# A change to a kernel

A Trainium2 kernel in Tile. Each change is traced through the code before it is run; then its result is given, and at the end why.

## The inputs

From the reference program:

~~~python
D_MODEL = 1024
BATCH = 1
SEQ = 256
DEPTH = 1
N_MEM = 256
NORM_EPS = 1e-6
NEG_INF = -1e30
MIX_WIDTH = D_MODEL
MOBA_WIDTH = MIX_WIDTH // 2
RET_WIDTH = MIX_WIDTH - MOBA_WIDTH
MOBA_HEAD_DIM = 64
MOBA_HEADS = MOBA_WIDTH // MOBA_HEAD_DIM
MOBA_BLOCK = 256
MOBA_TOPK = 3
MOBA_Q_BLOCK = 32
ROPE_THETA = 500000.0
ROPE_DIM = MOBA_HEAD_DIM // 4
RET_HEADS = 4
RET_V_DIM = RET_WIDTH // RET_HEADS
RET_QK_DIM = RET_V_DIM // 2
RET_CHUNK = 128
RET_THETA = 10000.0
CROSS_HEADS = 4
CROSS_HEAD_DIM = D_MODEL // CROSS_HEADS
D_FF = -(-8 * D_MODEL // (3 * 256)) * 256
W_MQ = MOBA_WIDTH
W_MK = MOBA_WIDTH
W_MV = MOBA_WIDTH
W_RQ = RET_HEADS * RET_QK_DIM
W_RK = RET_HEADS * RET_QK_DIM
W_RV = RET_WIDTH
W_RG = RET_WIDTH
IN_PROJ_WIDTH = W_MQ + W_MK + W_MV + W_RQ + W_RK + W_RV + W_RG
kernel_name = "hymba_moba_retnet_sandwich_layer"
_drawn_inputs = setup_inputs
def setup_inputs(seed: int = 0) -> dict:
    key = jax.random.key(seed)
    ks = jax.random.split(key, 16)
    def w(k, shape, fan_in):
        return jax.random.normal(k, shape, jnp.float32) * (fan_in ** -0.5)
    def gain(k):
        return 1.0 + 0.05 * jax.random.normal(k, (DEPTH, D_MODEL), jnp.float32)
    return {
        "x": jax.random.normal(ks[0], (BATCH, SEQ, D_MODEL), jnp.float32),
        "mem": jax.random.normal(ks[1], (BATCH, N_MEM, D_MODEL), jnp.float32),
        "g_pre_mix": gain(ks[2]),
        "w_in": w(ks[3], (DEPTH, D_MODEL, IN_PROJ_WIDTH), D_MODEL),
        "w_out": w(ks[4], (DEPTH, MIX_WIDTH, D_MODEL), MIX_WIDTH),
        "g_post_mix": gain(ks[5]),
        "g_pre_cross": gain(ks[6]),
        "g_mem": gain(ks[7]),
        "w_cq": w(ks[8], (DEPTH, D_MODEL, D_MODEL), D_MODEL),
        "w_ckv": w(ks[9], (DEPTH, D_MODEL, 2 * D_MODEL), D_MODEL),
        "w_co": w(ks[10], (DEPTH, D_MODEL, D_MODEL), D_MODEL),
        "g_post_cross": gain(ks[11]),
        "g_pre_ffn": gain(ks[12]),
        "w_gate_up": w(ks[13], (DEPTH, D_MODEL, 2 * D_FF), D_MODEL),
        "w_down": w(ks[14], (DEPTH, D_FF, D_MODEL), D_FF),
        "g_post_ffn": gain(ks[15]),
    }
def setup_inputs(seed=0):
    import zlib
    import numpy as np
    out = dict(_drawn_inputs(seed))
    spreads = {}
    factors = {}
    for name, (base, spread) in spreads.items():
        noise = np.random.default_rng([zlib.crc32(name.encode()), seed]).standard_normal(out[name].shape)
        drawn = base * np.exp(spread * noise) if base else spread * noise
        out[name] = __import__('jax').numpy.asarray(drawn.astype(out[name].dtype))
    for name, factor in factors.items():
        out[name] = (out[name] * factor).astype(out[name].dtype)
    return out
~~~

## The kernel

This version passes the check below. Parts that the changes do not touch are left out, as marked.

~~~python
from contextlib import ExitStack
import concourse.bass as bass
import concourse.tile as tile
from concourse import mybir
from concourse._compat import with_exitstack
F32 = mybir.dt.float32
F32R = mybir.dt.float32r
BF16 = mybir.dt.bfloat16
AF = mybir.ActivationFunctionType
ALU = mybir.AluOpType
AX = mybir.AxisListType
P = 128
D = 1024
EPS = 1e-6
# ... lines 15 to 22 stand in the diff
ON_CHIP = (3, 4, 2, 1)
# ... lines 24 to 30 stand in the diff
ROW_TILES = tuple(int(what[1:]) for what in USE if what[0] == "r")
ROWS_AT = FFN_Q
SEVEN_AT = ROWS_AT + 2 * len(ROW_TILES)
DOWN_AT = SEVEN_AT + 8 * len(SEVEN)
WAIT = {
    "cpb0": 2, "cpb1": 1, "cpv0": 7, "cpv1": 1, "cu0": 3, "cu1": 4, "ex_c0": 2, "ex_c1": 1, "ex_m00": 0,
    "ex_m10": 0, "ex_m11": 5, "f0_0": 8, "f0_1": 5, "g_add": 1, "g_silu": 5, "gate0": 3, "gate1": 6,
    "gp1": 5, "gp2": 0, "k_add": 0, "k_hl": 3, "lag": 2, "ret": 9, "low": 6, "mq": 0, "mb": 0, "mrow": 4, "ms": 21, "mst": 5,
# ... lines 39 to 42 left out
    "xs": 11, "fg0": 4, "fg1": 0, "xw_cross0": 4, "xw_cross1": 3, "xw_mix0": 4, "xw_mix1": 0,
# ... lines 44 to 48 left out
def tile_hybrid_layer(
    ctx: ExitStack,
# ... lines 51 to 55 left out
    gpost: bass.AP,
    consts: bass.AP,
    weights: bass.AP,
    out: bass.AP,
):
# ... lines 61 to 68 stand in the diff
    pt4 = ctx.enter_context(tc.tile_pool(name="pt4", bufs=3))
    actp = ctx.enter_context(tc.tile_pool(name="actp", bufs=1))
    sm = ctx.enter_context(tc.tile_pool(name="sm", bufs=12))
    psS = ctx.enter_context(tc.tile_pool(name="psS", bufs=1, space=bass.MemoryType.PSUM))
    psB = ctx.enter_context(tc.tile_pool(name="psB", bufs=1, space=bass.MemoryType.PSUM))
    psC = ctx.enter_context(tc.tile_pool(name="psC", bufs=1, space=bass.MemoryType.PSUM))
    def tok(t):
        return slice(t * P, (t + 1) * P)
    def tmp2k(name):
        return t2k.tile([P, 512], F32, tag="t2k", name=name)
# ... lines 79 to 81 left out
    def accS(name, slot=None):
# ... lines 83 to 86 left out
    def accB(name, slot=None):
# ... lines 88 to 100 left out
    x_sb = cpool.tile([P, 2, D], F32, tag="x", name="x_sb")
    junk = cpool.tile([P, D], BF16, tag="junk", name="junk")
# ... lines 103 to 108 left out
    T = {}
    rstd = {}
    emitted = set()
    def need(*keys):
        missing = [k for k in keys if k not in emitted]
        assert not missing, missing
# ... lines 115 to 175 stand in the diff
            if plus is not None:
                nc.vector.tensor_tensor(out=raw, in0=raw, in1=sums[(g, plus)][:, part, :], op=ALU.add)
            if more is not None:
# ... lines 179 to 186 stand in the diff
            nc.vector.tensor_scalar(v[:, :n], ss0, EPS, None, op0=ALU.add)
        else:
            nc.vector.tensor_scalar(v[:, :n], ss0, ss1, EPS, op0=ALU.add, op1=ALU.add)
        r = cpool.tile([P, 8], F32, tag=f"r_{key}", name=f"r_{key}")
        nc.gpsimd.tensor_tensor(out=r[:, :n], in0=v[:, :n], in1=mhalf[:, :n], op=ALU.pow)
        rstd[key] = r
        return r
    def mean_square(dst, src, n):
        nc.scalar.activation(junk[:, :n], src, AF.Square, scale=1.0 / 32.0, accum_out=dst)
    def gain_split(name, g, src, k):
        dst, cols = T[name], slice(0, 256)
        emitted.update(((name, k, 0), (name, k, 1)))
        nc.scalar.activation(dst[:, 0, k, cols], src, AF.Copy, scale=gp[:, g, k:k + 1])
        nc.vector.scalar_tensor_tensor(dst[:, 1, k, cols], src, gp[:, g, k:k + 1], dst[:, 0, k, cols].bitcast(F32),
                                       op0=ALU.mult, op1=ALU.subtract)
    def split4(name, k0, t, c, n=4):
        dst = T[name][:, 0] if name == "fT" else T[name]
        nc.scalar.activation(dst[:, 0, k0:k0 + n, tok(t)], c[:, :n, :], AF.Copy)
        nc.vector.tensor_tensor(out=dst[:, 1, k0:k0 + n, tok(t)], in0=c[:, :n, :],
                                in1=dst[:, 0, k0:k0 + n, tok(t)].bitcast(F32), op=ALU.subtract)
        emitted.update((name, k, t) for k in range(k0, k0 + n))
    def evac(dst, acc, r):
        nc.scalar.activation(dst, acc, AF.Copy, scale=r)
    def row_rms(key):
# ... lines 211 to 214 left out
        nc.scalar.activation(T[f"R_{key}"], c[:, 0:2, :].rearrange("p t k -> p (t k)"), AF.Copy)
    active = []
    step_no = [0]
    resumed = [0]
    def spawn(gen, wait=0):
        active.append([step_no[0] + wait, gen])
    def run_side():
        for item in list(active):
            while item[0] <= step_no[0]:
                resumed[0] += 1
                try:
                    item[0] = step_no[0] + next(item[1])
                except StopIteration:
                    active.remove(item)
                    break
    def moba_qk(kind, t, acc):
        nat = tmp2k(f"nat_{kind}{t}")
        evac(nat, acc, rstd[f"x{t}"][:, 0:1])
        v = nat.rearrange("p (h d) -> p h d", h=8)
        tmp = tmp2k(f"rt_{kind}{t}")
# ... lines 235 to 242 left out
        nc.vector.tensor_tensor(out=v[:, :, 0:16], in0=rc, in1=rt, op=ALU.add)
        yield WAIT[f"rope_{kind}{t}"]
        c = accC(f"c_{kind}{t}")
        for j in range(4):
            nc.tensor.transpose(c[:, j, :], nat[:, j * P:(j + 1) * P], ident)
        nc.scalar.activation(T[f"{kind}T"][:, :, tok(t)], c, AF.Copy)
        emitted.add(f"{kind}{t}")
    def softmax_unit(key, n, keys, scale, fill, row=None, finish=None, after=None):
        hn = n // 2
        s = T.get(f"s_{key}") or [accS(f"s_{key}{b}") for b in range(2)]
# ... lines 253 to 255 left out
        sums = small(f"sum_{key}")
        rs = small(f"rs_{key}")
        p = p4.tile([P, D], F32, tag="p4", name=f"p_{key}")
# ... lines 259 to 292 left out
    def masked_banks(t, g):
# ... lines 294 to 297 left out
        one, two = [s.rearrange("p (h k) -> p h k", k=keys) for s in T[f"s_m{t}{g}"]]
# ... lines 299 to 301 left out
    def moba_unit(t, g, after=None):
# ... lines 303 to 343 left out
    def ret_qk(t, acc):
# ... lines 345 to 360 left out
        nc.scalar.activation(T["rkT"][:, :, tok(t)], c[:, 2:4, :], AF.Copy)
        emitted.add(f"rqk{t}")
    def ret_scores():
        need("rqk0", "rqk1")
        for kb in range(2):
# ... lines 366 to 368 left out
            for j in range(2):
                for e in range(2):
                    rows = slice(64 * e, 64 * e + 64)
                    nc.tensor.matmul(s[e][:, j * n:(j + 1) * n], T["rkT"][rows, j, tok(kb)],
                                     T["rqT"][rows, j, kb * P:256], start=True, stop=True)
            for e in range(2):
                if kb == 0 or e == 0:
                    buf = tmp2k(f"ra{kb}{e}")
# ... lines 377 to 382 left out
    def ret_out(t):
        need("rv0", f"rv{t}")
        o = accS(f"ro{t}")
        v = T["rv"]
        for h in range(4):
            dst = o[:, h * P:(h + 1) * P]
            nc.tensor.matmul(dst, T[f"ra0{h % 2}"][:, h // 2, tok(t)], v[:, 0, h * P:(h + 1) * P], start=True, stop=(t == 0),
                             skip_group_check=True)
            if t == 1:
                nc.tensor.matmul(dst, T[f"ra1{h % 2}"][:, h // 2, :], v[:, 1, h * P:(h + 1) * P], start=False, stop=True,
# ... lines 393 to 398 left out
        on = tmp2k(f"on{t}")
# ... lines 400 to 404 left out
    def ret_gate(t, acc):
        sg = tmp2k(f"rsg{t}")
        nc.scalar.activation(sg, acc, AF.Silu, scale=rstd[f"x{t}"][:, 0:1])
        on = T[f"ron{t}"]
# ... lines 409 to 415 left out
    sums_x = {}
    def load_gpost(i, wait=0):
        if wait:
            yield wait
        g = cpool.tile([P, D], F32, tag="gpost", name=f"gpost{i}")
        nc.sync.dma_start(g, gpost[i:i + 1, :].to_broadcast([P, D]))
        T["gpost"] = g
        yield 0
    def post_half(stage, t, half, acc):
        key = f"{stage}{t}"
        if key not in posts:
# ... lines 427 to 429 left out
        cg[half] = tmp2k(f"cg_{key}{half}")
        nc.vector.tensor_tensor(out=cg[half], in0=acc, in1=T["gpost"][:, half * 512:(half + 1) * 512], op=ALU.mult)
    def post_add(stage, t):
        ss, cg = posts.pop(f"{stage}{t}")
        r = inv_rms(f"p_{stage}{t}", ss[:, 0:1], ss[:, 1:2])
        for half in range(2):
            xs = x_sb[:, t, half * 512:(half + 1) * 512]
            nc.vector.scalar_tensor_tensor(xs, cg[half], r[:, 0:1], xs, op0=ALU.mult, op1=ALU.add)
    def post_and_pre(stage, t, g, dst_name, key):
        post_add(stage, t)
        yield WAIT[f"xa_{stage}{t}"]
        ss = small(f"ssx_{stage}{t}")
# ... lines 442 to 453 stand in the diff
                k = half * 4 + j
                nc.tensor.transpose(a[:, j * P:(j + 1) * P], src[:, k * P:(k + 1) * P], ident)
            for j in range(4):
                k = half * 4 + j
                nc.scalar.activation(dst[:, 0, k, tok(t)], a[:, j * P:(j + 1) * P], AF.Copy, scale=gp[:, g, k:k + 1])
            for j in range(4):
                k = half * 4 + j
# ... lines 461 to 467 stand in the diff
        if stage == "cross" and t == 1 and SEVEN:
            spawn(token_sums(), WAIT["ts"])
    def keep_tokens(t, half, g, a):
        for j in range(4):
            k = half * 4 + j
            if k % 2 == 0 and t == 0:
                sums_x[k // 2] = tmp2k(f"xs{k // 2}")
            nc.scalar.activation(sums_x[k // 2][:, (k % 2) * 256 + t * P:(k % 2) * 256 + t * P + P],
                                 a[:, j * P:(j + 1) * P], AF.Copy, scale=gp[:, g, k:k + 1])
        emitted.add(("xs", half, t))
        yield 0
    def tri(dst, a, b, start, stop):
        nc.tensor.matmul(dst, a[0], b[0], start=start, stop=False, skip_group_check=True)
        nc.tensor.matmul(dst, a[0], b[1], start=False, stop=False, skip_group_check=True)
        nc.tensor.matmul(dst, a[1], b[0], start=False, stop=stop, skip_group_check=True)
    def hi_lo(hi, lo, src):
        nc.scalar.activation(hi, src, AF.Copy)
        nc.vector.tensor_tensor(out=lo, in0=src, in1=hi.bitcast(F32), op=ALU.subtract)
    def half_tiles(name):
        return [pt4.tile([P, 4, 256], F32R, tag="pt4", name=f"{name}{i}") for i in range(2)]
    def cross_unit(t):
        def fill(s):
            qh, ql, kh, kl = T["cqh"], T["cql"], T["ckh"], T["ckl"]
            for h in range(4):
                for kk in range(2):
                    k = 2 * h + kk
                    tri(s[h // 2][:, (h % 2) * 256:(h % 2 + 1) * 256],
                        (qh[:, k, tok(t)], ql[k // 4][:, k % 4, tok(t)]), (kh[:, k, :], kl[:, k, :]), kk == 0, kk == 1)
                if h == 1:
                    yield WAIT[f"sc_c{t}"]
            emitted.add(f"cs{t}")
        def finish(b, src):
            if "pth" not in T:
                need("cs0", "cs1")
                T["pth"] = actp.tile([P, 8, 256], F32R, tag="ret", name="pth")
                T["ptl"] = half_tiles("ptl")
            hi_lo(T["pth"][:, 4 * b:4 * b + 4, tok(t)], T["ptl"][b][:, :, tok(t)], src)
            emitted.add(f"pc{t}{b}")
        return softmax_unit(f"c{t}", 4, 256, 0.0625, fill, rstd[f"x1{t}"], finish)
    def cross_pv(hp):
        need(f"pc0{hp}", f"pc1{hp}")
        for pair in range(2):
            a = accS(f"co{hp}{pair}").rearrange("p (j q) -> p j q", j=2)
            k0 = 4 * hp + 2 * pair
            h = k0 // 2
            for i in range(2):
                n = slice((k0 + i) * P, (k0 + i + 1) * P)
                for mb in range(2):
                    tri(a[:, i, :], (T["cvh"][:, mb, n], T["cvl"][:, mb, n]),
                        (T["pth"][:, 2 * h + mb, :], T["ptl"][hp][:, 2 * pair + mb, :]), mb == 0, mb == 1)
            hi_lo(T["oT"][:, 0, k0:k0 + 2, :], T["oT"][:, 1, k0:k0 + 2, :], a)
            emitted.update(("oT", k0 + i, t) for i in range(2) for t in range(2))
            if pair == 0:
                yield WAIT[f"cpb{hp}"]
    def ffn_gate_T(i, acc):
        buf = tmp2k(f"sg{i}")
        T[f"sg{i}"] = buf
        sg = buf[:, 0:256]
        nc.scalar.activation(sg, acc[:, 256:512], AF.Copy)
        yield WAIT["g_add"]
        nc.vector.tensor_tensor(out=sg, in0=acc[:, 0:256], in1=sg, op=ALU.add)
        yield WAIT["g_silu"]
        nc.scalar.activation(sg, sg, AF.Silu)
        emitted.add(f"sg{i}")
    def ffn_up_T(i, acc):
        buf = T.pop(f"sg{i}")
        f = buf[:, 256:512]
        nc.scalar.activation(f, acc[:, 256:512], AF.Copy)
        yield WAIT["u_add"]
        nc.vector.tensor_tensor(out=f, in0=acc[:, 0:256], in1=f, op=ALU.add)
        yield WAIT["u_mul"]
        need(f"sg{i}")
# ... lines 540 to 543 left out
        dst = T["f5"] if i >= 20 else T["fT"][:, (i // 4) % 2]
        hi_lo(dst[:, 0, i % 4, :], dst[:, 1, i % 4, :], f)
        emitted.update(("fT", i, t) for t in range(2))
        if i < 20:
            emitted.difference_update(("fT", i - 8, t) for t in range(2))
    def token_sums():
# ... lines 550 to 558 stand in the diff
                                    op=ALU.subtract)
            nc.vector.tensor_tensor(out=c[:, 256:384], in0=c[:, 128:256], in1=x[:, 0:P], op=ALU.subtract)
            nc.vector.tensor_tensor(out=c[:, 384:512], in0=c[:, 256:384], in1=x[:, 256:384], op=ALU.add)
            yield WAIT["ts0"]
            hi_lo(T["comb"][i][:, 0].rearrange("p c m -> p (c m)"), T["comb"][i][:, 1].rearrange("p c m -> p (c m)"), c)
            emitted.add(f"comb{i}")
            yield WAIT["ts1"]
    def token_operand(m, i):
        plain_k = {1: (2 * i, 0), 2: (2 * i + 1, 0), 4: (2 * i + 1, 1)}
        if m in plain_k:
            k, t = plain_k[m]
            return T["x2T"][:, 0, k, tok(t)], T["x2T"][:, 1, k, tok(t)]
        need(f"comb{i}")
        c = {7: 0, 5: 1, 6: 2, 3: 3}[m]
        return T["comb"][i][:, 0, c, :], T["comb"][i][:, 1, c, :]
    def f_store(g, t, f):
# ... lines 575 to 577 left out
        dst = T["fT"][:, g % 2]
        nc.scalar.activation(dst[:, 0, :, tok(t)], c, AF.Copy)
        nc.vector.tensor_tensor(out=dst[:, 1, :, tok(t)], in0=c, in1=dst[:, 0, :, tok(t)].bitcast(F32), op=ALU.subtract)
        emitted.update(("fT", 4 * g + i, t) for i in range(4))
        emitted.difference_update(("fT", 4 * g - 8 + i, t) for i in range(4))
    parts = {}
    def seven_done(g, m, acc):
        if m == 1:
            accs[(g, "Z")] = home_bank(g, "Z")
            nc.scalar.activation(accs[(g, "Z")], acc, AF.Copy)
        elif m in (5, 6):
            parts[(g, m)] = tmp2k(f"s{m}_{g}")
            nc.scalar.activation(parts[(g, m)], acc, AF.Copy)
        elif m == 2:
            parts[(g, 1)] = tmp2k(f"s1_{g}")
            nc.scalar.activation(parts[(g, 1)], acc, AF.Silu)
            emitted.add(("silu", g))
        elif m == 3:
            need(("silu", g))
            f = parts[(g, 6)]
            nc.vector.tensor_tensor(out=f, in0=acc, in1=f, op=ALU.subtract)
            nc.vector.tensor_tensor(out=f, in0=f, in1=parts[(g, 1)], op=ALU.mult)
            yield WAIT["s_t0"]
            f_store(g, 0, f)
        elif m == 7:
            nc.vector.tensor_tensor(out=parts[(g, 5)], in0=parts[(g, 5)], in1=acc, op=ALU.subtract)
        else:
            sg = tmp2k(f"sg1_{g}")
            nc.scalar.activation(sg, acc, AF.Silu)
            yield WAIT["s_mul"]
            nc.vector.tensor_tensor(out=sg, in0=parts[(g, 5)], in1=sg, op=ALU.mult)
# ... lines 609 to 611 left out
    def final(t, n):
        nc.sync.dma_start(out[tok(t), n], x_sb[:, t, n])
    def in_done(chunk, t, acc):
# ... lines 615 to 623 left out
        elif chunk == 3:
            evac(T["rv"][:, t, :], acc, rstd[f"x{t}"][:, 0:1])
            emitted.add(f"rv{t}")
# ... lines 627 to 631 left out
        else:
            evac(T["mv"][:, t, :], acc, rstd[f"x{t}"][:, 0:1])
            emitted.add(f"mv{t}")
# ... lines 635 to 674 left out
    def co_done(c, t, acc):
        post_half("cross", t, c, acc)
        if c == 1:
            spawn(post_and_pre("cross", t, 3, "x2T", "x2"))
            if t == 1:
                spawn(load_gpost(2, WAIT["gp2"]))
    def down_done(half, acc):
# ... lines 682 to 684 left out
        ss, cg = posts.pop("ffn0")
        mean_square(ss[:, 1:2], acc, 512)
        r = inv_rms("p_ffn0", ss[:, 0:1], ss[:, 1:2])
        cg[1] = tmp2k("cg_ffn01")
        nc.vector.tensor_tensor(out=cg[1], in0=acc, in1=T["gpost"][:, 512:1024], op=ALU.mult)
        for h in range(2):
            xs = x_sb[:, 0, h * 512:(h + 1) * 512]
            nc.vector.scalar_tensor_tensor(xs, cg[h], r[:, 0:1], xs, op0=ALU.mult, op1=ALU.add)
        for a, b in zip(FIRST_OUT, FIRST_OUT[1:]):
            final(0, slice(a, b))
    ends = []
    def last_done(a, b, src):
        if not ends:
            T["cg"] = p4.tile([P, D], F32, tag="p4", name="cg_ffn1")
            T["ss"] = small("ss_ffn1")
        ends.append(a)
# ... lines 701 to 705 left out
        if n == 2:
            T["ss_sum"] = small("ss_sum")
            nc.vector.tensor_tensor(out=T["ss_sum"][:, 0:1], in0=ss[:, 0:1], in1=ss[:, 1:2], op=ALU.add)
        if n == 3:
            for a, b in zip(LAST_OUT, LAST_OUT[1:]):
                xs = x_sb[:, 1, a:b]
                nc.vector.scalar_tensor_tensor(xs, cg[:, a:b], r[:, 0:1], xs, op0=ALU.mult, op1=ALU.add)
                final(1, slice(a, b))
    steps = []
    nq = [0]
    def col_steps(order, tiles, done, st, skip=0):
        count, seen = {}, {}
        for c, _ in order:
            count[c] = count.get(c, 0) + 1
        base = nq[0]
        nq[0] += len(order)
        seqs = [(i, t) for ts in tiles for i in range(len(order)) for t in ts]
        for i, t in seqs:
            c, kp = order[i]
            s = seen.get((c, t), 0)
# ... lines 726 to 728 left out
            steps.append(("col", base + i, t, st, kp, (c, t), s == 0, s + 1 == count[c], done))
    def row_steps(tiles, done, st):
        for i in tiles:
            for half in range(2):
                steps.append(("row", nq[0], half, st, i, done))
            nq[0] += 1
# ... lines 735 to 742 left out
    early = [(c, kp) for kp in range(4) for c in (0, 1)]
    for q in range(EARLY):
        for c in range(2):
            steps.append(("first", q, c))
            if q == 0 and c == 0:
                steps.append(("none", 0))
    col_steps(early, both, in_done, "xT", EARLY)
    for c in range(2, 6):
        col_steps(plain([c]), both, in_done, "xT")
    mark("out")
    for c in range(2):
        col_steps([(c, kp) for kp in (2, 3, 0, 1)], both, out_done, "mixT")
    mark("k")
    row_steps(range(8), k_done, "memT")
    mark("cq")
    row_steps(range(8), cq_done, "x1T")
# ... lines 759 to 764 stand in the diff
        return ffn_up_T(i - 100, acc) if i >= 100 else ffn_gate_T(i, acc)
    def add(q_item):
        items.append(q_item)
        return len(items) - 1
    def seven_items(g, w0):
        b = {"11": w0, "12": w0 + 2, "21": w0 + 4, "22": w0 + 6}
        one, two, three = HOMES[g][:3]
        held = HOMES[g][3] if three else None
        here = g in ON_CHIP
        plus = {1: three if held == "12" else None, 5: two if here else None, 6: three if held == "21" else None,
                3: three if held == "12" else None}
        more = {1: "12", 5: "22", 6: "21", 3: "12"}
        chain = {m: (kind, w, home, plus.get(m), None if plus.get(m) else more.get(m))
                 for m, kind, w, home in ((1, "first", "11", one), (3, "first", "22", two), (5, "sum", None, one),
                                          (6, "sum", None, one), (7, "sum", None, two), (4, "sum", None, one))}
        if held == "21":
            chain[2] = ("first", "21", three, None, None)
        if held == "12":
            for part in range(2):
                beside[(g, one, part)] = (three, b["12"] + part)
        made = {(2, part): ("w", b["21"] + part) for part in range(2)}
        for m, (kind, source, home, plus, more) in chain.items():
            for part in range(2):
                made[(m, part)] = (kind, b[source] + part if source else None, g, home, part, plus,
                                   None if more is None else b[more] + part, m)
        return made
    def seven_step(g, m, part, q):
        acc = {1: "X", 6: "X", 7: "X", 4: "X", 2: "Z", 5: "Y", 3: "Y"}[m]
        begin = part == 0 and m in (1, 5)
        steps.append(("seven", q, g, m, part, acc, begin))
    place = {}
    made = {g: seven_items(g, SEVEN_AT + 8 * n) for n, g in enumerate(SEVEN)}
    for what in SPLIT + [f"d{k}" for k in DOWN_END]:
        if what[0] == "r":
            w = ROWS_AT + 2 * ROW_TILES.index(int(what[1:]))
            place[what] = [add(("w", w + up)) for up in range(2)]
        elif what[0] == "d":
            place[what] = add(("w", DOWN_AT + int(what[1:])))
        else:
            place[what] = [add(made[int(what[0])][(int(what[2]), part)]) for part in range(2)]
    for what in USE:
        if what[0] == "r":
            for up in range(2):
                for half in range(2):
                    steps.append(("row", place[what][up], half, "x2T", int(what[1:]) + 100 * up, gu_done))
        elif what[0] == "d":
            k = int(what[1:])
            for t in range(2):
                steps.append(("down", place[what], t, k // 4, k % 4, (0, 1)))
        else:
            for part in range(2):
                seven_step(int(what[0]), int(what[2]), part, place[what][part])
    blocks = [(place[f"d{k}"], k) for k in DOWN_END]
    for q, k in blocks:
        steps.append(("down", q, 0, k // 4, k % 4, (0, 1)))
    for half, piece in ((1, (0, 256)), (0, (0, 512)), (1, (256, 512))):
        for q, k in blocks:
            steps.append(("down", q, 1, k // 4, k % 4, (half,), piece))
    NQ = len(items)
    for tag in ("qv", "kT", "ret"):
        used = [q for q, item in enumerate(items) if item[0] != "w" and tag in (item[3], item[5])]
        kept[tag] = used[0], used[-1]
    loads, last_read = {}, {}
    for q, item in enumerate(items):
        if item[0] == "w":
            continue
        kind, w, g, home, part, plus = item[:6]
        if kind == "first":
            firsts[q] = [(g, home, part, w)]
            if (g, home, part) in beside:
                firsts[q].append((g, beside[(g, home, part)][0], part, beside[(g, home, part)][1]))
            for key in firsts[q]:
                loads.setdefault(key[:2], []).append(key)
        for h in (home, plus):
            if h:
                last_read[(g, h)] = q
    if HOME_LOADS != "early":
        for home in ("kT", "qv", "ret"):
            users = [key for key in loads if key[1] == home]
            for a, b in zip(users, users[1:]):
                follows[b] = a
                released.setdefault(last_read[a], []).extend(sorted(loads[b], key=lambda k: k[2]))
    last_use, first_use = {}, {}
    for i, s in enumerate(steps):
        last_use[s[1]] = i
        first_use.setdefault(s[1], i)
    due = {NQ: len(steps)}
    for q in reversed(range(NQ)):
        due[q] = min(first_use[q], due[q + 1] - 1)
    after = {}
    for q, item in enumerate(items):
# ... lines 856 to 863 stand in the diff
    warm = accC("warm").rearrange("p j k -> p (j k)")
    def one(n):
        return nc.const_aps.tensor(1.0, [P, n], BF16)
    for _ in range(WARM):
        nc.tensor.matmul(warm, one(P), one(512), start=True, stop=True)
    qv = actp.tile([P, 2048], F32, tag="qv", name="qv")
    T["qT"] = qv[:, 0:1024].rearrange("p (j m) -> p j m", j=4)
    T["mv"] = qv[:, 1024:2048].rearrange("p (t d) -> p t d", t=2)
    kr = actp.tile([P, 2048], F32, tag="kT", name="kr")
    T["kT"] = kr[:, 0:1024].rearrange("p (j m) -> p j m", j=4)
    T["rqT"] = kr[:, 1024:1536].rearrange("p (j m) -> p j m", j=2)
    T["rkT"] = kr[:, 1536:2048].rearrange("p (j m) -> p j m", j=2)
    rvd = actp.tile([P, 2048], F32, tag="ret", name="rvd")
    T["rv"] = rvd[:, 0:1024].rearrange("p (t d) -> p t d", t=2)
# ... lines 878 to 895 stand in the diff
    def mem_stats():
        mn = []
        for t in range(2):
            m = pt4.tile([P, D], F32, tag="pt4", name=f"memn{t}")
            nc.sync.dma_start(m, mem[tok(t), :])
            mn.append(m)
# ... lines 902 to 904 left out
        for t in range(2):
            ss = small(f"ss_mem{t}")
            mean_square(ss[:, 0:1], mn[t], D)
# ... lines 908 to 910 left out
    def x_load():
        for t in range(2):
            nc.sync.dma_start(x_sb[:, t, :], x[tok(t), :])
        nc.sync.dma_start(cst[:, :C_DEC], consts[:, :C_DEC])
        yield 0
    def x_stats():
        for t in range(2):
            ss = small(f"ss_x{t}")
            mean_square(ss[:, 0:1], x_sb[:, t, :], D)
            inv_rms(f"x{t}", ss[:, 0:1])
        yield 0
    def mem_split():
        mr = [p4.tile([P, 4, 256], F32, tag="p4", name=f"mr{i}") for i in range(2)]
        for i in range(2):
            nc.sync.dma_start(mr[i], memT[:, 4 * i:4 * i + 4, :])
        yield 4
        st_tile("memT", "stA")
# ... lines 928 to 951 stand in the diff
        if i == starts["out"] - 2:
            spawn(mem_split(), 0)
        if i == starts["k"]:
            st_tile("x1T", "stB")
            T["ckh"] = actp.tile([P, 8, 256], F32R, tag="kT", name="ckh")
            T["ckl"] = actp.tile([P, 8, 256], F32R, tag="qv", name="ckl")
        if i == starts["cq"]:
            T["cqh"] = actp.tile([P, 8, 256], F32R, tag="ret", name="cqh")
# ... lines 960 to 966 stand in the diff
            T["fT"] = f
# ... lines 968 to 994 stand in the diff
        elif s[0] == "row":
            _, q, half, st, nt, done = s
            if half == 0:
                accs["row"] = accB(f"acc{i}", 1 + q % 2 if q >= FFN_Q else None)
            acc = accs["row"]
            if half == 0:
                need(*[(st, k, t) for k in range(8) for t in range(2)])
# ... lines 1002 to 1004 left out
            ops = [(k, 1) for k in wide] + [(k, 0) for k in narrow]
            if q % 2 and half == 0:
                ops = ops[2:] + ops[:2]
            for k, w in ops:
# ... lines 1009 to 1018 stand in the diff
        elif s[0] == "down":
            _, q, t, j, kk, halves = s[:6]
            c0, c1 = s[6] if len(s) > 6 else (0, 512)
            for half in halves:
                dk = (t, half)
                first = dk not in downs
                if first:
                    downs[dk] = accS(f"down{t}{half}")
                acc = downs[dk]
                last = 4 * j + kk == DOWN_END[-1]
# ... lines 1029 to 1036 stand in the diff
                nc.tensor.matmul(bank, fl, wh, start=False, stop=last, skip_group_check=True)
                if last and t:
                    last_done(half * 512 + c0, half * 512 + c1, bank)
                elif last:
                    down_done(half, acc)
        elif s[0] == "seven":
            _, q, g, m, part, name, begin = s
# ... lines 1044 to 1055 stand in the diff
        if i in opening:
            opening[i]()
        if i in late:
            spawn(late[i]())
        run_side()
        quiet = resumed[0] == 0
        resumed[0] = 0
# ... lines 1063 to 1069 stand in the diff
                near = due[q] - i <= (WAIT["near"] if i - split_at[q - 1] >= 2 else WAIT["now"])
            else:
# ... lines 1072 to 1077 stand in the diff
def _layout(inputs):
    import numpy as np
    a = {k: np.asarray(v) for k, v in inputs.items()}
    def cols(w, c0, order, n=512):
        return [w[kp * 256:(kp + 1) * 256, c0:c0 + n].reshape(2, P, n).transpose(1, 0, 2).reshape(P, 2 * n)
# ... lines 1083 to 1086 left out
    blocks += [w_in[k * P:(k + 1) * P, 0:D] for k in k4]
# ... lines 1088 to 1094 left out
    def rows(w, i):
        return [w[:, i * P:(i + 1) * P].reshape(8, P, P).transpose(1, 0, 2).reshape(P, D)]
# ... lines 1097 to 1102 left out
    for half in range(2):
# ... lines 1104 to 1109 left out
    def quarter(k_half, c0):
        ks = [2 * i + k_half for i in range(4)]
        return [np.concatenate([gu[k * P:(k + 1) * P, c0:c0 + 512] for k in ks[2 * b:2 * b + 2]], axis=1) for b in range(2)]
    def seven(j):
        return [b for k_half in range(2) for c0 in (512 * j, ff + 512 * j) for b in quarter(k_half, c0)]
# ... lines 1115 to 1118 left out
    weights = np.stack(blocks)
# ... lines 1120 to 1126 left out
    c[:, C_ID:C_ID + P] = np.eye(P, dtype=f4)
    i = np.arange(P)
    c[:, C_MASK + P:C_MASK + 2 * P] = np.where(i[None, :] <= i[:, None], 0.0, -1e30)
    pos = np.arange(256, dtype=f4)
    m_inv = np.power(f4(500000.0), -np.arange(8, dtype=f4) * f4(2.0) / f4(16)).astype(f4)
    r_inv = (f4(1.0) / np.power(f4(10000.0), np.linspace(0.0, 1.0, 32, dtype=f4))).astype(f4)
    for inv, oc, os_ in ((m_inv, C_MCOS, C_MSIN), (r_inv, C_RCOS, C_RSIN)):
        ang = pos[:, None] * inv[None, :]
        co, si = np.cos(ang), np.sin(ang)
        d = 2 * inv.shape[0]
        for t in range(2):
            rows = slice(t * P, (t + 1) * P)
            c[:, oc + t * d:oc + (t + 1) * d] = np.concatenate([co[rows], co[rows]], axis=1)
            c[:, os_ + t * d:os_ + (t + 1) * d] = np.concatenate([-si[rows], si[rows]], axis=1)
    diff = np.arange(256, dtype=np.float64)[None, :] - i[:, None]
# ... lines 1142 to 1145 left out
    return {
# ... lines 1147 to 1152 left out
        "weights": weights,
    }
def kernel(**inputs):
# ... lines 1156 to 1161 left out
    for name, v in _layout(inputs).items():
        arrays[f"in_{name}_dram"] = v
        args.append(nc.dram_tensor(f"in_{name}_dram", v.shape, _mybir.dt.from_np(v.dtype), kind="ExternalInput").ap())
    args.append(nc.dram_tensor("out_0_dram", (256, D), _mybir.dt.float32, kind="ExternalOutput").ap())
# ... lines 1166 to 1169 left out
~~~

## The check

Each version is built for the chip and then run in the instruction-level simulator with its race detector on. The run must end, and the outputs must be finite and agree with the reference within bounds. A version can fail by a data race, a semaphore race, a deadlock, NaN or inf, wrong values, a read of memory that it has not written, or a refusal by the build. The simulator fills memory that was never written with NaN and refuses most reads of bytes that still belong to an earlier tile. Tile gives a tile its slot at its first write; tiles of one tag take their slots in the order in which the code first writes them, while other ready work may be reordered; a deadlock over slots is found when the kernel is built. The race detector takes semaphore waits and drains, with what follows from them, as order. Queue order serves between TensorE's matmuls and transposes, except in the row-tile case below; on another engine it does not order a compute instruction's write after an earlier compute instruction's read, whatever the distance. It also counts as data races, when nothing orders them, two engines on one PSUM bank and 32-partition quadrant, reads included; two matmuls from different row tiles of one tiling mode into one bank and quadrant; and two Pool instructions in which different Q7 cores both read or both write the same 16 partitions, the cores being counted from each operand's start partition. A wait on an engine's compute instruction covers its earlier compute instructions. Most reads of SBUF or PSUM bytes last written under another tensor's name are refused, padding included.

## Change 1, to the kernel above

~~~diff
--- before.py
+++ after.py
@@ -15,8 +15,11 @@
 MOBA_HEADS = 8
 RET_HEADS = 4
 CROSS_HEADS = 4
-RING = 9
+PAGES = 24
 RAW = 6
+CO_HELD = (2, 3)
+PT_HELD = 1
+KEEP_X = 1
 FFN_Q = 64
 HOMES = {0: ('kT', 'qv', None, ''), 1: ('ret', 'qv', None, ''), 2: ('qv', 'kT', 'ret', '21'), 3: ('qv', 'kT', 'ret', '21'), 4: ('kT', 'qv', 'ret', '12')}
 SEVEN = tuple(HOMES)
@@ -24,7 +27,7 @@
 HOME_LOADS = "late-pool"
 USE = '0:1 1:1 0:2 1:2 r20 r21 0:5 0:6 0:3 0:7 0:4 d20 1:5 d0 1:6 d1 1:3 d2 d3 1:7 d21 1:4 2:1 d4 2:2 2:5 2:6 2:3 2:7 d5 2:4 3:1 d7 3:2 d9 d6 d8 3:5 3:6 3:3 3:7 d10 3:4 d11 d12 d13 d14 4:1 4:5 4:2 4:6 4:3 4:7 d15 4:4'.split()
 SPLIT = '0:1 1:1 0:2 1:2 r20 0:5 r21 0:6 0:3 0:7 0:4 d20 1:5 d0 1:6 d1 1:3 d2 d3 1:7 d21 1:4 2:1 2:2 d4 2:5 2:6 2:3 2:7 d5 2:4 3:2 3:1 d7 d6 d9 d8 3:5 3:3 3:6 3:7 3:4 d10 d12 d11 d14 d13 4:1 4:2 4:5 4:6 4:3 d15 4:7 4:4'.split()
-LEAD = 4
+LEAD = 12
 DOWN_END = (16, 17, 18, 19)
 FIRST_OUT = (0, 512, 768, 1024)
 LAST_OUT = (0, 768, 1024)
@@ -61,8 +64,7 @@
     nc = tc.nc
     ctx.enter_context(tc.manual_schedule())
     cpool = ctx.enter_context(tc.tile_pool(name="cpool", bufs=1))
-    hlp = ctx.enter_context(tc.tile_pool(name="hlp", bufs=RING))
-    rawp = ctx.enter_context(tc.tile_pool(name="rawp", bufs=RAW))
+    pagep = ctx.enter_context(tc.tile_pool(name="pagep", bufs=1))
     stp = ctx.enter_context(tc.tile_pool(name="stp", bufs=1))
     t2k = ctx.enter_context(tc.tile_pool(name="t2k", bufs=7))
     p4 = ctx.enter_context(tc.tile_pool(name="p4", bufs=2))
@@ -115,61 +117,84 @@
     def st_tile(name, tag):
         T[f"{name}_k"] = stp.tile([P, 8, 512], F32R, tag=tag, name=name)
         T[name] = T[f"{name}_k"].rearrange("p k (s m) -> p s k m", s=2)
-    raws, hls = {}, {}
+    hls, raws = {}, {}
     items = [("w", q) for q in range(FFN_Q)]
-    queue = []
+    queue, early, loaded = [], [], set()
     sums = {}
     def load_home(engine, g, home, part, w):
         if part == 0:
             sums[(g, home)] = actp.tile([P, 2, D], F32, tag=home, name=f"sum_{home}{g}")
         engine.dma_start(sums[(g, home)][:, part, :], weights[w])
-    def load_weight():
-        if not queue:
-            return
-        free = ("oT", 7, 1) in emitted
-        q = queue.pop(next(n for n, q in enumerate(queue) if free or items[q][0] == "w"))
-        kind, w = items[q][:2]
-        if kind == "w":
-            raws[q] = rawp.tile([P, D], F32, tag="raw", name=f"raw{q}")
-            nc.sync.dma_start(raws[q], weights[w])
-        else:
-            for key in firsts[q]:
-                if key[:2] not in follows:
-                    load_home(nc.sync, *key)
-            load_weight()
-    homes = {}
-    ringed = []
+        loaded.add((g, home, part))
+    slots, kept, loans, page_free = {}, {}, {}, {}
     split_at = {}
-    kept = {}
     beside = {}
     firsts, follows, released = {}, {}, {}
-    def free_home(q, i):
-        if len(ringed) < RING or last_use[ringed[-RING]] + WAIT["lag"] <= i:
-            return "hl"
+    def pages(i):
+        tags = [f"g{n}" for n in range(PAGES)]
+        tags = [tag for tag in tags if page_free.get(tag, -1) <= i]
+        return sorted(tags, key=lambda tag: page_free.get(tag, -1))
+    def take_page(name, dtype, tag, until):
+        page_free[tag] = until
+        return pagep.tile([P, D], dtype, tag=tag, name=name)
+    def free_slots(q, i):
+        tags = []
+        if CO_AT <= q < CO_AT + 8 and i >= starts["co"] - 1:
+            tags += [f"st{n}" for n, k in enumerate(CO_HELD) if q == CO_AT + k]
         if q >= FFN_Q and ("oT", 7, 1) in emitted:
-            for tag, (a, b) in kept.items():
-                if not a - WAIT["ret"] < q <= b and (tag not in homes or last_use[homes[tag]] + WAIT["lag"] <= i):
-                    return tag
-        return None
-    def split_weight(q, parts=1, home="hl"):
+            tags += [tag for tag, (a, b) in kept.items() if q > b or q <= a - WAIT["ret"] and not any(key[1] == tag for key in loaded)]
+        tags = [tag for tag in tags if tag not in slots or last_use[slots[tag]] + WAIT["lag"] <= i]
+        if tags:
+            return tags[:1]
+        two = pages(i - WAIT["lag"])[:2]
+        return two if len(two) == 2 else []
+    def take_slot(q, tags):
+        if len(tags) == 2:
+            hls[q] = [take_page(f"hl{q}{e}", F32R, tag, last_use[q]) for e, tag in enumerate(tags)]
+            return
+        tag = tags[0]
+        slots[tag] = q
+        if tag[:2] == "st":
+            if not loans:
+                loans["st"] = stp.tile([P, 2, 2, D], F32R, tag="stA", name="co_hl")
+            hls[q] = [loans["st"][:, int(tag[2]), e, :] for e in range(2)]
+        else:
+            h = actp.tile([P, 2, D], F32R, tag=tag, name=f"hl{q}")
+            hls[q] = [h[:, e, :] for e in range(2)]
+    def take_raw(q, i):
+        tag = pages(i)[0]
+        raws[q] = (take_page(f"raw{q}", F32, tag, 10 ** 6), tag)
+        return raws[q][0]
+    def load_weight(i=-1, most=99):
+        if ("oT", 7, 1) in emitted:
+            for q in [q for q in early if pending_split and q <= pending_split[0] + LEAD
+                      and all(key[:2] in follows or key[1] not in slots or last_use[slots[key[1]]] <= i for key in firsts[q])]:
+                early.remove(q)
+                for key in firsts[q]:
+                    if key[:2] not in follows:
+                        load_home(nc.sync, *key)
+        while queue and most:
+            if len(raws) >= RAW or not pages(i):
+                return
+            q = queue.pop(0)
+            most -= 1
+            nc.sync.dma_start(take_raw(q, i), weights[items[q][1]])
+    def split_weight(q, parts=1, tags=None):
         kind = items[q][0]
         if kind == "w":
-            raw = raws.pop(q)
+            raw, page = raws.pop(q)
         else:
-            g, tag, part = items[q][2:5]
-            raw = sums[(g, tag)][:, part, :]
-        if home == "hl":
-            ringed.append(q)
-            h = hlp.tile([P, 2, D], F32R, tag="hl", name=f"hl{q}")
-        else:
-            homes[home] = q
-            h = actp.tile([P, 2, D], F32R, tag=home, name=f"hl{q}")
+            g, home, part = items[q][2:5]
+            raw = sums[(g, home)][:, part, :]
+        take_slot(q, tags)
+        if kind == "w":
+            page_free[page] = step_no[0]
+        hi, lo = hls[q]
         w = D // parts
         for i in range(parts):
             n = slice(i * w, (i + 1) * w)
-            nc.scalar.activation(h[:, 0, n], raw[:, n], AF.Copy)
-            nc.vector.tensor_tensor(out=h[:, 1, n], in0=raw[:, n], in1=h[:, 0, n].bitcast(F32), op=ALU.subtract)
-        hls[q] = h
+            nc.scalar.activation(hi[:, n], raw[:, n], AF.Copy)
+            nc.vector.tensor_tensor(out=lo[:, n], in0=raw[:, n], in1=hi[:, n].bitcast(F32), op=ALU.subtract)
         split_at[q] = step_no[0]
         if kind != "w":
             plus, more = items[q][5:7]
@@ -179,8 +204,6 @@
                 nc.gpsimd.dma_start(raw, weights[more], accum_op=ALU.add)
             for key in released.get(q, ()):
                 load_home(nc.gpsimd if HOME_LOADS == "late-pool" else nc.sync, *key)
-        if kind == "w":
-            load_weight()
     def inv_rms(key, ss0, ss1=None, n=1):
         v = small(f"v_{key}")
         if ss1 is None:
@@ -442,12 +465,12 @@
         mean_square(ss[:, 0:1], x_sb[:, t, :], D)
         inv_rms(f"{key}{t}", ss[:, 0:1])
         yield WAIT[f"xw_{stage}{t}"]
-        dst = T[dst_name]
         src = x_sb[:, t, :]
         if stage == "cross":
             src = p4.tile([P, D], F32, tag="p4", name=f"xn{t}")
             nc.scalar.activation(src, x_sb[:, t, :], AF.Copy, scale=rstd[f"{key}{t}"][:, 0:1])
             yield WAIT[f"xn{t}"]
+        dst = T[dst_name]
         for half in range(2):
             a = accS(f"xt_{stage}{t}{half}")
             for j in range(4):
@@ -461,7 +484,7 @@
                 nc.vector.scalar_tensor_tensor(dst[:, 1, k, tok(t)], a[:, j * P:(j + 1) * P], gp[:, g, k:k + 1],
                                                dst[:, 0, k, tok(t)].bitcast(F32), op0=ALU.mult, op1=ALU.subtract)
                 emitted.add((dst_name, k, t))
-            if stage == "cross":
+            if stage == "cross" and KEEP_X:
                 spawn(keep_tokens(t, half, g, a), WAIT[f"xk{t}"])
             if half == 0:
                 yield WAIT[f"xh_{stage}{t}"]
@@ -550,9 +573,17 @@
         T["comb"] = [(pt4 if i < 3 else p4).tile([P, 2, 4, P], F32R, tag="pt4" if i < 3 else "p4", name=f"comb{i}")
                      for i in range(4)]
         for i in range(4):
-            need(("xs", i // 2, 0), ("xs", i // 2, 1))
-            x = sums_x[i]
-            pair = x.rearrange("p (e m) -> p e m", e=2)
+            if KEEP_X:
+                need(("xs", i // 2, 0), ("xs", i // 2, 1))
+                x = sums_x[i]
+                pair = x.rearrange("p (e m) -> p e m", e=2)
+            else:
+                need(*[("x2T", 2 * i + e, t) for e in range(2) for t in range(2)])
+                x = tmp2k(f"xs{i}")
+                pair = x.rearrange("p (e m) -> p e m", e=2)
+                ks = slice(2 * i, 2 * i + 2)
+                nc.vector.tensor_tensor(out=pair, in0=T["x2T"][:, 0, ks, :].bitcast(F32),
+                                        in1=T["x2T"][:, 1, ks, :].bitcast(F32), op=ALU.add)
             c = tmp2k(f"cs{i}")
             nc.vector.tensor_tensor(out=c[:, 0:256].rearrange("p (e m) -> p e m", e=2),
                                     in0=x[:, 0:256].rearrange("p (e m) -> p e m", e=2), in1=pair[:, :, P:256],
@@ -759,6 +790,7 @@
     mark("v")
     col_steps(plain([0, 1]), both, v_done, "memT")
     mark("co")
+    CO_AT = nq[0]
     col_steps([(0, 0), (0, 1), (1, 0), (1, 1), (0, 2), (0, 3), (1, 2), (1, 3)], first_then, co_done, "oT")
     mark("ffn")
     def gu_done(i, acc):
@@ -856,8 +888,10 @@
         if item[0] == "sum":
             after[q] = max(p for p in range(q) if items[p][0] != "w" and items[p][2:5] == item[2:5])
     nc.gpsimd.memset(mhalf, -0.5)
-    raws[0] = rawp.tile([P, D], F32, tag="raw", name="raw0")
-    nc.scalar.dma_start(raws[0][:, 0:512], weights[0, :, 0:512])
+    pending_split = list(range(2, NQ))
+    for q in range(2):
+        take_raw(q, -1)
+    nc.scalar.dma_start(raws[0][0][:, 0:512], weights[0, :, 0:512])
     xr = [p4.tile([P, 4, 256], F32, tag="p4", name=f"xr{i}") for i in range(2)]
     nc.scalar.dma_start(xr[0][:, 1, :], gx[:, 288:544])
     nc.scalar.preload_act_table(AF.Exp)
@@ -878,18 +912,16 @@
     T["decay"] = rvd[:, 1024:2048].rearrange("p (h i) -> p h i", h=RET_HEADS)
     st_tile("xT", "stA")
     st_tile("mixT", "stB")
-    raws[1] = rawp.tile([P, D], F32, tag="raw", name="raw1")
     nc.sync.dma_start(xg, gx[:, 0:288])
-    nc.sync.dma_start(raws[0][:, 512:1024], weights[0, :, 512:1024])
-    nc.sync.dma_start(raws[1][:, 0:512], weights[1, :, 0:512])
-    nc.sync.dma_start(raws[1][:, 512:1024], weights[1, :, 512:1024])
+    nc.sync.dma_start(raws[0][0][:, 512:1024], weights[0, :, 512:1024])
+    nc.sync.dma_start(raws[1][0][:, 0:512], weights[1, :, 0:512])
+    nc.sync.dma_start(raws[1][0][:, 512:1024], weights[1, :, 512:1024])
     nc.sync.dma_start(xr[0][:, 2:4, :], gx[:, 544:1056].rearrange("p (k m) -> p k m", k=2))
-    queue[:] = sorted((q for q in range(2, len(items)) if items[q][0] in ("w", "first")),
-                      key=lambda q: q if items[q][0] == "w" else q - LEAD + 0.5)
-    load_weight()
-    load_weight()
+    queue[:] = [q for q in range(2, NQ) if items[q][0] == "w"]
+    early[:] = [q for q in range(NQ) if items[q][0] == "first"]
+    load_weight(-1, 2)
     nc.sync.dma_start(xr[1], gx[:, 1056:2080].rearrange("p (k m) -> p k m", k=4))
-    load_weight()
+    load_weight(-1, 1)
     def x_split(*ks):
         for k in ks:
             gain_split("xT", 0, xr[k // 4][:, k % 4, :], k)
@@ -928,24 +960,24 @@
         for k in range(8):
             gain_split("memT", 2, mr[k // 4][:, k % 4, :], k)
             yield 1
-    raw = raws.pop(0)
-    hls[0] = hlp.tile([P, 2, D], F32R, tag="hl", name="hl0")
-    ringed.append(0)
+    raw, page = raws.pop(0)
+    take_slot(0, free_slots(0, 99))
+    page_free[page] = -1
+    hi, lo = hls[0]
     for c in range(2):
         n = slice(c * 512, (c + 1) * 512)
         if c == 0:
-            nc.vector.tensor_copy(hls[0][:, 0, n], raw[:, n])
+            nc.vector.tensor_copy(hi[:, n], raw[:, n])
             gain_split("xT", 0, xg[:, 32:288], 0)
         else:
-            nc.scalar.activation(hls[0][:, 0, n], raw[:, n], AF.Copy)
-        nc.vector.tensor_tensor(out=hls[0][:, 1, n], in0=raw[:, n], in1=hls[0][:, 0, n].bitcast(F32), op=ALU.subtract)
-    load_weight()
+            nc.scalar.activation(hi[:, n], raw[:, n], AF.Copy)
+        nc.vector.tensor_tensor(out=lo[:, n], in0=raw[:, n], in1=hi[:, n].bitcast(F32), op=ALU.subtract)
+    load_weight(-1, 1)
     x_split(1)
-    split_weight(1, 2)
+    split_weight(1, 2, free_slots(1, 99))
     x_split(2, 3)
     opening = {4: lambda: x_split(4, 5), 7: lambda: x_split(6, 7)}
     late = {WAIT["xd"]: x_load, WAIT["xs"]: x_stats, WAIT["ms"]: mem_stats}
-    pending_split = list(range(2, NQ))
     accs, downs = {}, {}
     for i, s in enumerate(steps):
         step_no[0] = i
@@ -960,7 +992,7 @@
             T["cql"] = half_tiles("cql")
         if i == starts["v"]:
             st_tile("oT", "stB")
-        if i == starts["co"]:
+        if i == starts["co"] + CO_HELD[-1] + 9:
             st_tile("x2T", "stA")
         if i == starts["ffn"]:
             f = stp.tile([P, 2, 2, 4, 256], F32R, tag="stB", name="fT")
@@ -968,27 +1000,27 @@
         if s[0] == "first":
             _, q, c = s
             need(("xT", q, 0))
-            h = hls[q][:, :, c * 512:(c + 1) * 512]
+            h = [w[:, c * 512:(c + 1) * 512] for w in hls[q]]
             for a, (hx, hw) in enumerate(((0, 0), (1, 0), (0, 1))):
                 for t in range(2):
                     begin = q == 0 and a == 0
                     if begin:
                         accs[(c, t)] = accS(f"acc{c}{t}")
-                    nc.tensor.matmul(accs[(c, t)], T["xT"][:, hx, q, tok(t)], h[:, hw, :], start=begin, stop=False)
+                    nc.tensor.matmul(accs[(c, t)], T["xT"][:, hx, q, tok(t)], h[hw], start=begin, stop=False)
         elif s[0] == "col":
             _, q, t, st, kp, key, first, last, done = s
             if first:
                 accs[key] = accC(f"acc{i}").rearrange("p j k -> p (j k)") if st == "memT" and key == (1, 0) else accB(f"acc{i}")
             acc = accs[key]
-            h = hls[q].rearrange("p s (k n) -> p s k n", k=2)
+            h = [w.rearrange("p (k n) -> p k n", k=2) for w in hls[q]]
             for kk in range(2):
                 k = 2 * kp + kk
                 need((st, k, t))
                 xh = T[st][:, 0, k, tok(t)]
                 xl = T[st][:, 1, k, tok(t)]
-                nc.tensor.matmul(acc, xh, h[:, 0, kk, :], start=(first and kk == 0), stop=False)
-                nc.tensor.matmul(acc, xh, h[:, 1, kk, :], start=False, stop=False)
-                nc.tensor.matmul(acc, xl, h[:, 0, kk, :], start=False, stop=(last and kk == 1))
+                nc.tensor.matmul(acc, xh, h[0][:, kk, :], start=(first and kk == 0), stop=False)
+                nc.tensor.matmul(acc, xh, h[1][:, kk, :], start=False, stop=False)
+                nc.tensor.matmul(acc, xl, h[0][:, kk, :], start=False, stop=(last and kk == 1))
             if last:
                 del accs[key]
                 done(key[0], t, acc)
@@ -1009,10 +1041,10 @@
                 begin = half == 0 and (k, w) == ops[0]
                 end = half == 1 and (k, w) == ops[-1]
                 if w:
-                    nc.tensor.matmul(acc, hls[q][:, 0, k * P:(k + 1) * P], T[f"{st}_k"][:, k, :], start=begin, stop=end,
+                    nc.tensor.matmul(acc, hls[q][0][:, k * P:(k + 1) * P], T[f"{st}_k"][:, k, :], start=begin, stop=end,
                                      skip_group_check=True)
                 else:
-                    nc.tensor.matmul(acc[:, 0:256], hls[q][:, 1, k * P:(k + 1) * P], T[st][:, 0, k, :], start=begin,
+                    nc.tensor.matmul(acc[:, 0:256], hls[q][1][:, k * P:(k + 1) * P], T[st][:, 0, k, :], start=begin,
                                      stop=end, skip_group_check=True)
             if half == 1:
                 spawn(done(nt, acc))
@@ -1029,8 +1061,8 @@
                 need(("fT", 4 * j + kk, t))
                 f = T["f5"] if j == 5 else T["fT"][:, j % 2]
                 fh, fl = f[:, 0, kk, tok(t)], f[:, 1, kk, tok(t)]
-                wh = hls[q][:, 0, half * 512 + c0:half * 512 + c1]
-                wl = hls[q][:, 1, half * 512 + c0:half * 512 + c1]
+                wh = hls[q][0][:, half * 512 + c0:half * 512 + c1]
+                wl = hls[q][1][:, half * 512 + c0:half * 512 + c1]
                 bank = acc[:, c0:c1]
                 nc.tensor.matmul(bank, fh, wh, start=first, stop=False, skip_group_check=True)
                 nc.tensor.matmul(bank, fh, wl, start=False, stop=False, skip_group_check=True)
@@ -1044,12 +1076,12 @@
             if begin:
                 accs[(g, name)] = home_bank(g, name)
             acc = accs[(g, name)]
-            h = hls[q].rearrange("p s (k n) -> p s k n", k=2)
+            h = [w.rearrange("p (k n) -> p k n", k=2) for w in hls[q]]
             for kk in range(2):
                 xh, xl = token_operand(m, 2 * part + kk)
                 end = part == 1 and kk == 1
                 for n, (a, w) in enumerate(((xh, 0), (xh, 1), (xl, 0))):
-                    nc.tensor.matmul(acc, a, h[:, w, kk, :], start=begin and kk == 0 and n == 0, stop=end and n == 2,
+                    nc.tensor.matmul(acc, a, h[w][:, kk, :], start=begin and kk == 0 and n == 0, stop=end and n == 2,
                                      skip_group_check=True)
             if part == 1:
                 spawn(seven_done(g, m, accs[(g, name)]))
@@ -1063,7 +1095,7 @@
         if pending_split:
             q = pending_split[0]
             paced = q <= 2 + WAIT["pace"] * 0.01 * i
-            home = free_home(q, i)
+            home = (q in raws if items[q][0] == "w" else items[q][2:5] in loaded) and free_slots(q, i)
             hold = 0 <= i - starts["ffn"] + WAIT["hold0"] < WAIT["hold"] and q - s[1] > WAIT["hold_low"]
             if q >= FFN_Q:
                 paced = q not in after or split_at[after[q]] + WAIT["sum"] <= i
@@ -1072,6 +1104,7 @@
                 near = q - s[1] <= WAIT["low"]
             if paced and home and not hold and (quiet or near):
                 split_weight(pending_split.pop(0), 2 if q < 4 else 1, home)
+        load_weight(i)
     step_no[0] += 1000
     run_side()
     assert not active and not pending_split
~~~

### Trace

1. Hunks, in order.
 - Constants: `RING` goes; `PAGES = 24`, `CO_HELD`, `PT_HELD`, `KEEP_X` arrive; `LEAD` goes 4→12.
 - Pools: `hlp` (9 × 8 KiB) and `rawp` (6 × 4 KiB) become `pagep`, bufs=1, tags g0..g23.
 - Bookkeeping: `pages`, `take_page`, `free_slots`, `take_slot`, `take_raw`, a new `load_weight`, `split_weight` with `tags`.
 - The load at the end of each `"w"` split goes; `load_weight(i)` runs at the end of each step.
 - `dst = T[dst_name]` moves below the yields; `x2T` (tag stA) is created 12 steps into "co".
 - The spawn of `keep_tokens` gains a `KEEP_X` condition, and `token_sums` gains a `KEEP_X` branch.
 - The prologue uses pages; `early[:]` holds the "first" items.
 - Matmul operands use `hls[q][0]` and `hls[q][1]` instead of one tile.
 - The split test adds "loaded" and `free_slots`.

2. Space. Before: 9·8192 + 6·4096 = 98304 bytes per partition. After: 24 · 1024 · 4 = 98304. `co_hl` is [P,2,2,1024] F32R = 16384 bytes, and stA's tiles [P,8,512] F32R are also 16384. Nothing grows.

3. Prologue by hand.
 - `take_raw` for q 0 and 1 gives g0 and g1, with `page_free` 10**6. `load_weight(-1, 2)` puts q 2, 3 into g2, g3, and `load_weight(-1, 1)` puts q 4 into g4.
 - `free_slots(0, 99)` calls `pages(97)`. The raw pages are excluded and the untouched ones sort first, so hl0 takes g5, g6. Then `page_free[g0] = -1`.
 - The next load puts raw5 in g0, after the instructions that read raw0 have been written, so the release covers them.
 - Does the argument 99 let hl1 take hl0's pages, whose last use is below 97? The sort key prefers -1, and g7, g8 still have it, so hl1 takes those.

4. Can a page be retaken while a later instruction still reads it? For hl pages `until` is `last_use[q]`. Raw takes need `page_free <= i`, and `load_weight(i)` stands after the matmuls of step i; hl takes need `i - lag`. A raw page stays at 10**6 through `take_slot(q, tags)`, which precedes `page_free[page] = step_no[0]`, so hi and lo never land on the raw being read. Middle trip: a split at step 100 sets its raw page to 100, and `load_weight(100)` may retake it, with both readers already written. All accesses of an old tile thus precede the first write of the next on its tag, and Tile supplies the semaphores. No slot cycle arises.

5. Name check. `early` is bound first as a list, then again as `early = [(c, kp) ...]`. The closure in `load_weight` sees the second binding. `early[:] = [...]` overwrites that list after `col_steps(early, ...)` has already appended its tuples to `steps`. No call of `load_weight` comes before that, and the calls do not look at it until `("oT", 7, 1)` is emitted. Harmless. `CO_AT` and `starts` are bound before `free_slots` is first called.

6. The stA loan. The first `co_hl` write needs `i >= starts["co"] - 1`, and the split stands after that step's matmuls. "v" reads memT through exactly that step, so every memT reader comes before. The slots serve q = CO_AT+2 and CO_AT+3.
 - When are they last read? `first_then` is not printed. With all of tile 0 and then all of tile 1, q CO_AT+3 is read at co+3 and co+11, and `x2T` is created at co + 3 + 9 = co+12, just past it. The 9 = 8 + 1 agrees with that reading.

7. Is `T["x2T"]` looked up before co+12? For t=0 the last c=1 step is co+7, where `co_done` spawns `post_and_pre`. It resumes after `xa_cross0`, then 4, then `xn0`; the lookup is at co + 11 + xa + xn0. Both waits are left out. One step in total is enough, because creation precedes `run_side` in step co+12. For t=1 it is co+15 or later. The lookup was moved below the yields, which removes the earlier demand at the very start. Only both waits being zero would fail, and the printed lines cannot settle that.

8. Home tags. kT begins at q 64 and ret at 66, so with `ret` 9 neither is lent beforehand. qv begins with 0:3, at q 80, so q ≤ 71 may borrow it.
 - Could the load for q 80 overwrite such a loan? `load_weight` demands `last_use[slots[key[1]]] <= i`. Item 71 is last used at ffn+7, while 0:3 is first used at ffn+20, so the load has room.
 - After part 0 is loaded, `loaded` blocks further loans until q > b, so no hl tile comes between parts 0 and 1. Loans after b follow every split that reads the sum tile.
 - `LEAD` 12 does not put the load before the cross-attention readers: the gate on `("oT", 7, 1)` remains.

9. Is a split possible before its data exists? `q in raws` or `items[q][2:5] in loaded` answers that. A "sum" item shares the key of its "first". The `plus` tile is not tested: for g 4, `(4,'ret')` comes from `released`, the same emission point as before, and splits stay in q order.

10. Can pages run dry, leaving a step without `hls[q]`? Raws hold at most 6 pages, leaving 18 for nine hl pairs, the old ring's capacity. If hls take more, up to 12 are live, all earlier in `SPLIT`; `USE` differs from it by a few items, so the coming steps find theirs and release pages. In "co" eight are held: 12 pages plus the loan, or 16 without it. At the end DOWN_END holds 8 pages with nothing left to split.

11. Operands. `h[w][:, kk, :]` is [P,512], `hls[q][0][:, k*P:(k+1)*P]` is [P,128], and the down slices are unchanged in width. The dtype is F32R as before and the matmul order and start flags are unchanged, so PSUM bits and banks behave as they did. With `KEEP_X = 1` the new token-sum branch is never traced.

12. Weighing. The riskiest new access is `co_hl` in stA between memT and `x2T`. It is closed by `i >= starts["co"] - 1` and by creation at co+12. The remaining risk lies in the unprinted waits and `first_then`, where a build stop or a slot cycle would be met first. The forecast is that the version passes.

Verdict before the run: it passes the check (chance of passing: 84 in 100).

### Result

The version passed the check.

## Why change 1 passed

A near version deadlocked:

~~~text
DeadlockException: Deadlock detected!
Tile hl70_2288 (needed by I-2289, InstActivation from kernel.py::196) is waiting for a slot of tag 'qv' of pool 'actp' (bufs=1); all of that tag's slots are held by sum_qv0_2264.
Tile raw96_2414 (needed by I-2415, InstDMACopy from kernel.py::181) is waiting for a slot of tag 'g5' of pool 'pagep' (bufs=1); all of that tag's slots are held by raw72_1991.
If the tiles on a line above must be live at the same time, raise bufs= for their tag or give some of them another tag.
  line 1199, in kernel: with _tile.TileContext(nc) as tc:
~~~

From that version to this one:

~~~diff
--- before.py
+++ after.py
@@ -143,5 +143,5 @@
             tags += [f"st{n}" for n, k in enumerate(CO_HELD) if q == CO_AT + k]
         if q >= FFN_Q and ("oT", 7, 1) in emitted:
-            tags += [tag for tag, (a, b) in kept.items() if not a - WAIT["ret"] < q <= b]
+            tags += [tag for tag, (a, b) in kept.items() if q > b or q <= a - WAIT["ret"] and not any(key[1] == tag for key in loaded)]
         tags = [tag for tag in tags if tag not in slots or last_use[slots[tag]] + WAIT["lag"] <= i]
         if tags:
~~~

The riskiest place is lending the bufs=1 home tags of `actp` to split weights. The first `qv` sum is item 80 (`0:3`), so with `"ret": 9` any q ≤ 71 passes `q <= a - WAIT["ret"]`. With `LEAD = 12`, `load_weight` may fetch item 80 once `pending_split[0]` is 68, before items 68 to 71 are split.

The near version's test, `not a - WAIT["ret"] < q <= b`, looked only at q. Its message shows the result: `hl70_2288` waits for `qv`, held by `sum_qv0_2264`. That sum is read by the split of item 80, which the code writes after the split of item 70. The slot can therefore never be released. The second line, `raw96_2414` waiting for `g5` held by `raw72_1991`, is likely a consequence, since raw72 is released only by split 72, behind the stuck split 70.

This version adds `and not any(key[1] == tag for key in loaded)`, and `load_home` records each load there, so item 70 takes pages instead. The opposite order is closed in `load_weight`: a lent tag is loaded only when `last_use[slots[key[1]]] <= i`. Loans with `q > b` come after the last sum split of that tag. The deciding rule comes from the code and the message: a one-slot tag must not be asked for by an earlier-written instruction that the holder's release has to follow.

On a chip. No chip run of this version is shown, and a pass in the simulator leaves that open.

The trace in hindsight. The forecast was right. Step 8 decided it: q 80 as the first `qv` item, q ≤ 71 as the borrowing range, and "`loaded` blocks further loans". The near version's message confirms that this line is what matters. Two claims are false. Step 7 says that moving the lookup of `T[dst_name]` "removes the earlier demand at the very start". The diff shows that the old lookup already stood after the `xa` and `xw` yields, at co + 11 + xa for t=0, so the move puts only the `xn` yield before it. The new lookup point that step 7 computes is right. Step 10 says "At the end DOWN_END holds 8 pages". The four items all have `q > b` for the home tags, and `if tags: return tags[:1]` prefers a home. `kT` had never been lent before, so at least one item takes a home and at most 6 pages are held. The conclusion of step 10 stands. Steps 6 and 7 rested on the left-out `first_then` and on the unprinted waits `xa_cross0` and `xn0`. The pass settles that neither of them, nor the page supply of step 10, stops this build.

To carry over. When one-slot tags are lent to other tiles and their own loads are issued ahead, check both orders: a loan after the early load as well as the load after a loan. Take the largest index that the loan test admits and compare it with the lead of the loads.
